# A change to a kernel

A Trainium2 kernel in Tile. Each change is traced through the code before it is run; then its result is given, and at the end why.

## The inputs

From the reference program:

~~~python
D_MODEL = 1024
BATCH = 1
SEQ = 512
DEPTH = 1
RET_HEADS = 4
RET_QK_DIM = 128
RET_V_DIM = 256
RET_CHUNK = 128
RET_QK_WIDTH = RET_HEADS * RET_QK_DIM
RET_V_WIDTH = RET_HEADS * RET_V_DIM
ROPE_BASE = 10000.0
SGU_GROUPS = 4
SGU_GROUP_DIM = 256
SGU_CHUNK = 128
SGU_WIDTH = SGU_GROUPS * SGU_GROUP_DIM
IN_WIDTHS = (RET_QK_WIDTH, RET_QK_WIDTH, RET_V_WIDTH, RET_V_WIDTH, SGU_WIDTH, SGU_WIDTH, D_MODEL, D_MODEL)
IN_WIDTH = 7168
IN_SPLITS = (512, 1024, 2048, 3072, 4096, 5120, 6144)
PEER_HEADS = 8
PEER_N_KEYS = 128
PEER_N_EXPERTS = PEER_N_KEYS * PEER_N_KEYS
PEER_KEY_DIM = 256
PEER_HALF = PEER_KEY_DIM // 2
PEER_TOPK = 16
PEER_TOKEN_BLOCK = 128
N_MOD = 6
EPS = 1e-6
kernel_name = "hybrid_retention_sgu_peer_block"
_first_inputs = setup_inputs
_narrow_inputs = setup_inputs
~~~

The reference program's inputs, by name, type and shape:

~~~text
x: float32 [1, 512, 1024]
c: float32 [1, 1024]
w_ada: float32 [1, 1024, 6144]
b_ada: float32 [1, 6144]
norm1_g: float32 [1, 1024]
w_in: float32 [1, 1024, 7168]
ret_gn_g: float32 [1, 1024]
sgu_ln_g: float32 [1, 1024]
sgu_ln_b: float32 [1, 1024]
sgu_w: float32 [1, 4, 128, 128]
sgu_b: float32 [1, 4, 128]
w_ret_out: float32 [1, 1024, 1024]
w_sgu_out: float32 [1, 1024, 1024]
w_out: float32 [1, 1024, 1024]
norm2_g: float32 [1, 1024]
peer_w_q: float32 [1, 1024, 2048]
peer_sub_keys: float32 [1, 8, 2, 128, 128]
peer_u: float32 [1, 16384, 1024]
peer_v: float32 [1, 16384, 1024]
final_g: float32 [1024]
~~~

## The kernel

This version passes the check below. Parts that the changes do not touch are left out, as marked.

~~~python
from contextlib import ExitStack
import numpy as np
import concourse.bass as bass
import concourse.tile as tile
from concourse import mybir
from concourse._compat import with_exitstack
from concourse.masks import make_identity
F32 = mybir.dt.float32
F32R = mybir.dt.float32r
F16 = mybir.dt.float16
BF16 = mybir.dt.bfloat16
I32 = mybir.dt.int32
U32 = mybir.dt.uint32
AF = mybir.ActivationFunctionType
OP = mybir.AluOpType
AX = mybir.AxisListType
S, D = 512, 1024
NT = S // 128
ND = D // 128
H = 4
# ... lines 21 to 28 stand in the diff
TB = 32
TO = 16
GSC = 2.0 ** 14
GPU = 0.75
LA = 2
PRE = 4
RAMP = 0.5
class Stream:
    def __init__(self, nc, pool):
        self.nc, self.pool, self.units = nc, pool, []
        self.ra, self.sa = 5, 3
        self.nd = self.ns = self.ng = 0
        self.raw, self.hl = {}, {}
    def add(self, ap, prep=None):
        self.units.append((ap, prep))
    def dma(self, upto):
        while self.nd < min(upto, len(self.units)):
            t = self.pool.tile([128, 1024], F32, name="raw", tag="raw", bufs=5)
# ... lines 47 to 54 left out
    def split(self, upto):
        while self.ns < min(upto, len(self.units)):
# ... lines 57 to 60 left out
            h = self.pool.tile([128, 1024], F32R, name="wh", tag="wh", bufs=4)
            l = self.pool.tile([128, 1024], F32R, name="wl", tag="wl", bufs=4)
            self.nc.scalar.copy(h, r)
# ... lines 64 to 66 left out
            self.hl[k] = (h, l)
            self.ns += 1
    def get(self):
        k = self.ng
        self.ng += 1
        self.dma(k + self.ra)
        self.split(k + self.sa)
        self.split(k + 1)
        return self.hl.pop(k)
def plan():
    steps, bq, dq, pend = [], [], [], []
    t = {"P": 0.0, "V": 0.0, "n": 0, "credit": 0.0, "go": False}
    def ahead():
        while pend and pend[0][0] <= t["P"]:
            _, st, c = pend.pop(0)
            steps.append(st)
# ... lines 83 to 89 stand in the diff
    def pump():
        while (bq or dq) and t["V"] <= t["P"] + 6.0:
            if t["credit"] >= 1.0:
                t["credit"] -= 1.0
                steps.append(("gather",))
                t["V"] += 1.3
                continue
            st, c, after = (bq or dq).pop(0)
            while len(pend) > 1:
                steps.append(pend[0][1])
                t["P"] = max(t["P"], pend[0][0]) + pend[0][2]
                pend.pop(0)
            steps.append(st)
            if st[0] == "gstart":
                t["go"] = True
            t["V"] = max(t["V"], t["P"] - 2.0) + c
            if after is not None:
                pend.append((t["V"] + 1.0, after[0], after[1]))
    def score(hp):
        steps.append(("score", hp))
        t["P"] += 0.9
        dq.append((("st1", hp), 3.2, None))
        if hp % 2:
            dq.append((("st2", hp // 2), 3.4, None))
        if hp % 4 == 3:
            bq.append((("bst1", hp // 4), 4.2, None))
            bq.append((("bst2", hp // 4), 2.4, None))
    ahead()
    ahead()
    steps.append(("chainB",))
    ahead()
    for g in range(4):
        for u in range(4):
            if g and u:
                score(4 * (g - 1) + u)
            steps.append(("q", g, u))
            t["P"] += 5.2
            t["V"] += 1.15
            if g and not u:
                score(4 * (g - 1))
            pump()
    for u in range(4):
        score(12 + u)
    bq.append((("blist", 0), 4.0, None))
    bq.append((("blist", 1), 3.4, None))
    bq.append((("blist", 2), 4.2, None))
    bq.append((("gstart",), 0.0, None))
# ... lines 137 to 143 stand in the diff
    while bq or dq:
        pump()
        if bq or dq:
            ahead()
    while pend:
        ahead()
    for _ in range(t["n"] % 2):
        ahead()
    return steps, t["n"]
@with_exitstack
def block_kernel(ctx: ExitStack, tc: tile.TileContext, a, out, dbg=None):
    nc = tc.nc
    V, A, P, T = nc.vector, nc.scalar, nc.gpsimd, nc.tensor
    def pool(name, bufs=1, side=None, space=None):
        kw = {} if space is None else {"space": space}
        return tc.tile_pool(name=name, bufs=bufs, side=side, reuse_waits="tile", **kw) if space is None \
            else tc.tile_pool(name=name, bufs=bufs, **kw)
    def dump(name, ap, slot=None):
        if dbg is not None and name in dbg:
            nc.sync.dma_start(dbg[name] if slot is None else dbg[name][slot], ap)
    psum = ctx.enter_context(pool("psum", bufs=8, space=bass.MemoryType.PSUM))
    cp = ctx.enter_context(pool("cp"))
    dr = ctx.enter_context(pool("dr", space=bass.MemoryType.DRAM))
# ... lines 167 to 174 left out
    def rsqrt(p, dst, src, n, mul, tag):
# ... lines 176 to 178 left out
        A.activation(w, src, AF.Sqrt, scale=mul, bias=epsb)
        V.tensor_scalar(m, src, mul, EPS, op0=OP.mult, op1=OP.add)
# ... lines 181 to 186 left out
        V.tensor_scalar(w, w, -0.5, 1.5, op0=OP.mult, op1=OP.add)
        V.tensor_tensor(dst, w, r, op=OP.mult)
    wt = ctx.enter_context(pool("wt"))
    big_p = ctx.enter_context(pool("big"))
    tmp2 = ctx.enter_context(pool("tmp2"))
    tmp_cm = pool("tmp"); tmp = tmp_cm.__enter__()
    def big(shape, dt, name):
        return big_p.tile(shape, dt, name=name, tag="big", bufs=6)
# ... lines 195 to 205 left out
    def ada_dma(k, where=None, eng=None):
        ada_raw[k] = []
        for h in range(2):
            t = where[:, h] if where is not None else tmp.tile([128, 4, 256], F32, name="ada", tag="ada", bufs=4)
            (eng or P).dma_start(t, a["w_ada"][k, h])
            ada_raw[k].append(t)
    def ada_acc(k):
        acc = [tmp.tile([128, 256], F32, name="acc%d" % h, tag="acc", bufs=4) for h in range(2)]
        raw = ada_raw.pop(k)
        for j in range(4):
            for h in range(2):
                kc = 4 * h + j
                if j == 0:
                    A.activation(acc[h], raw[h][:, j, :], AF.Copy, scale=cT[:, kc:kc + 1])
                else:
                    V.scalar_tensor_tensor(acc[h], raw[h][:, j, :], cT[:, kc:kc + 1], acc[h], op0=OP.mult, op1=OP.add)
        V.tensor_tensor(acc[0], acc[0], acc[1], op=OP.add)
        return acc[0]
    mod = cp.tile([128, 4, 8], F32, name="mod")
    def ada_sum(acc, which, d, gcol):
        ps = bank()
        for s in range(2):
            T.matmul(ps[:, s:s + 1], acc[:, s * 128:(s + 1) * 128], ones[:, 0:1], start=True, stop=True)
        b = mod[:, 2 * which:2 * which + 2, d]
        V.tensor_tensor(b, ps[:, 0:2], cols[:, gcol + 1:gcol + 3, d], op=OP.add)
        V.tensor_scalar(mod[:, 2 * which + 1, d:d + 1], mod[:, 2 * which + 1, d:d + 1], 1.0, cols[:, gcol, d:d + 1],
                        op0=OP.add, op1=OP.mult)
    gates = cp.tile([128, 2, D], F32, name="gates")
    def gate_sum(acc, which, q):
        ps = bank()
        T.matmul(ps[:, 0:256], ones, acc, start=True, stop=True)
        g = gates[:, which, q * 256:(q + 1) * 256]
        V.tensor_tensor(g, ps[:, 0:256], g, op=OP.add)
    GQ, GK, GV, GG, GU, GSV, GA, GB = 0, 1, 2, 4, 6, 8, 10, 12
    ws = Stream(nc, wt)
    def add_group(w, g):
        for u in range(4):
            ws.add(w[g, u])
    def add_two(w, prep=None):
        for u in range(4):
            for g in range(2):
                ws.add(w[g, u], None if prep is None else (lambda r, g=g: prep(r, g)))
# ... lines 248 to 257 left out
    def gate_prep(r, g):
        V.tensor_tensor(r.rearrange("p (a n) -> p a n", a=2), r.rearrange("p (a n) -> p a n", a=2),
                        gates[:, 0:1, g * 512:(g + 1) * 512].to_broadcast([128, 2, 512]), op=OP.mult)
    add_two(a["w_out"], gate_prep)
    steps, NAH = plan()
    NCH = 128
    items = []
    ia, jf = 0, NAH
    while ia < NAH or jf < NCH:
        if jf < NCH and (jf < NAH + PRE or (jf - NAH - PRE) * (NAH - 6) < ia * (NCH - NAH - PRE)):
            items.append((jf, True))
            jf += 1
        else:
            items.append((ia, False))
            ia += 1
    for st in steps:
        if st[0] == "U":
            ws.add(a["uT"][st[1]])
        elif st[0] == "q":
            ws.add(a["w_q"][st[1], st[2]])
    for i in range(PRE):
        ws.add(a["uT"][items[i][0]])
    for i in range(NCH):
        if PRE <= i + LA < NCH and items[i + LA][1]:
            ws.add(a["uT"][items[i + LA][0]])
        ws.add(a["v"][items[i][0] * 128:(items[i][0] + 1) * 128, :])
    def unit_mm(mode, u, wH, wL, sH, sL, targets, dds=(0, 1)):
        wH = wH.rearrange("p (a n) -> p a n", a=2)
        wL = wL.rearrange("p (a n) -> p a n", a=2)
        for ps, b in targets:
            ab = slice(b * 128, (b + 1) * 128)
            for dd in dds:
                d = 2 * u + dd
                st, sp = (d == 0), (d == 7)
                if mode == "nat":
                    T.matmul(ps, sH[:, d, ab], wH[:, dd, :], start=st, stop=False)
                    T.matmul(ps, sH[:, d, ab], wL[:, dd, :], start=False, stop=False)
                    T.matmul(ps, sL[:, d, ab], wH[:, dd, :], start=False, stop=sp)
                else:
                    T.matmul(ps, wH[:, dd, ab], sH[:, d, :], start=st, stop=False)
                    T.matmul(ps, wH[:, dd, ab], sL[:, d, :], start=False, stop=False)
                    T.matmul(ps, wL[:, dd, ab], sH[:, d, :], start=False, stop=sp)
# ... lines 300 to 308 left out
        for ps, b in banks:
            evict(b, ps)
    xn = big([128, NT, D], F32, "xn")
    stage = [big([128, 2, 2, 4, 256], F32, "stage") for _ in range(3)]
# ... lines 313 to 327 left out
    for t in range(NT):
        scr = tmp2.tile([128, D], BF16, name="scr4", tag="t2", bufs=5)
        A.activation(scr, xn[:, t, :], AF.Square, accum_out=ss[:, t:t + 1])
    rsqrt(cp, rs, ss, NT, 1.0 / D, "rq")
# ... lines 332 to 336 left out
    hH = big([128, ND, S], F32R, "hH")
    hL = big([128, ND, S], F32R, "hL")
# ... lines 339 to 341 left out
    def xT(d):
        ps = bank()
        for t in range(NT):
            T.transpose(ps[:, t * 128:(t + 1) * 128], xn[:, t, d * 128:(d + 1) * 128], ident)
        return ps
    def to_hT(d, ps):
        w = tmp2.tile([128, S], F32, name="ht", tag="t2", bufs=5)
        A.activation(w, ps, AF.Identity, bias=mod[:, 0, d:d + 1], scale=mod[:, 1, d:d + 1])
        A.copy(hH[:, d, :], w)
        V.tensor_tensor(hL[:, d, :], w, hH[:, d, :].bitcast(F32), op=OP.subtract)
    def ev_sv(g):
        def f(b, ps):
            A.activation(svg[:, b, g * 512:(g + 1) * 512], ps, AF.Gelu)
        return f
    warm = bank()
    def warm_up(n):
        for _ in range(n):
            T.matmul(warm[:, 0:128], ones, ident, start=True, stop=True)
# ... lines 360 to 362 left out
    def st_a(d):
        if d < ND:
            accd[d] = ada_acc(d) if d else acc0
    def st_b(d):
        if d < ND:
            ada_sum(accd.pop(d), 0, d, 0)
            pss[d] = xT(d)
    def st_c(d):
        if d < ND:
# ... lines 372 to 379 left out
    for d in range(ND):
# ... lines 381 to 397 left out
    lnr = big([128, 2, D], F32, "lnr")
    svg = big([128, NT, D], F32, "svg")
    nc.sync.dma_start(lnr[:, 0, :], a["ln_g"].to_broadcast([128, D]))
    nc.sync.dma_start(lnr[:, 1, :], a["ln_b"].to_broadcast([128, D]))
    nc.sync.dma_start(rope, a["rope"])
    nc.sync.dma_start(wsT, a["wsT"])
    nc.sync.dma_start(bsb, a["sgu_b"].to_broadcast([128, 512]).rearrange("p (g t) -> p g t", g=4))
    nc.sync.dma_start(gates[:, 0, :], a["b_ada"][2:3, :].to_broadcast([128, D]))
    nc.sync.dma_start(gates[:, 1, :], a["b_ada"][5:6, :].to_broadcast([128, D]))
    ws.dma(12)
    for g in range(4):
        P.affine_select(wsT[:, g, :], wsT[:, g, :], pattern=[[1, 128]], compare_op=OP.is_ge, fill=0.0,
# ... lines 410 to 415 left out
    for ps, b in banks0:
        ev_sv(0)(b, ps)
    for ps, b in banks1:
# ... lines 419 to 421 left out
    def ada_bg():
        if ada_wait:
            k, acc = ada_wait.pop()
            if k < 12:
                gate_sum(acc, 0, k - 8)
            elif k < 20:
                ada_sum(acc, 1, k - 12, 3)
            else:
                gate_sum(acc, 1, k - 20)
# ... lines 431 to 434 left out
        ada_wait.append((k, ada_acc(k)))
# ... lines 436 to 441 left out
    def ln_stats():
        for t in range(NT):
            st = tmp.tile([128, 2, 6], F32, name="st", tag="st", bufs=2)
            for i in range(2):
                V.bn_stats(st[:, i, :], svg[:, t, i * 512:(i + 1) * 512])
            V.bn_aggr(mv[:, t, :], st)
        rsqrt(cp, lrs, mv[:, :, 1], NT, 1.0, "rq")
    def ln_apply(t):
        v = svg[:, t, :]
        V.scalar_tensor_tensor(v, v, mv[:, t, 0:1], lnr[:, 0, :], op0=OP.subtract, op1=OP.mult)
        V.scalar_tensor_tensor(v, v, lrs[:, t:t + 1], lnr[:, 1, :], op0=OP.mult, op1=OP.add)
    qk = big([128, 2, H, S], F32, "qk")
    def ev_rope(w):
        def f(b, ps):
            x = ps.rearrange("p (h d) -> p h d", h=H)
            x1, x2 = x[:, :, 0:64], x[:, :, 64:128]
            cb = rope[:, b, 0:1, :].to_broadcast([128, H, 64])
            sb = rope[:, b, 1:2, :].to_broadcast([128, H, 64])
            r = tmp2.tile([128, H, 128], F32, name="rr", tag="t2", bufs=5)
            u = tmp.tile([128, H, 64], F32, name="ru", tag="ru", bufs=2)
# ... lines 462 to 464 left out
            u = tmp.tile([128, H, 64], F32, name="ru", tag="ru", bufs=2)
            V.tensor_tensor(r[:, :, 64:128], x1, sb, op=OP.mult)
            V.tensor_tensor(u, x2, cb, op=OP.mult)
            V.tensor_tensor(r[:, :, 64:128], r[:, :, 64:128], u, op=OP.add)
            pend.append((w, b, r))
        return f
    pend = []
    def rope_tr():
        w, b, r = pend.pop(0)
        ps = bank()
        for h in range(H):
            T.transpose(ps[:, h * 128:(h + 1) * 128], r[:, h, :], ident)
        A.copy(qk[:, w, :, b * 128:(b + 1) * 128], ps.rearrange("p (h t) -> p h t", h=H))
    yH = yL = None
    mixed = {}
    def mix(cc):
        g = cc // 2
        ps = bank()
        for t in range(NT):
            T.matmul(ps[:, t * 128:(t + 1) * 128], svg[:, t, cc * 128:(cc + 1) * 128], wsT[:, g, :],
                     start=True, stop=True)
        m = tmp2.tile([128, NT, 128], F32, name="mx", tag="t2", bufs=5)
        V.tensor_tensor(m, ps.rearrange("p (n t) -> p n t", n=NT), bsb[:, g:g + 1, :].to_broadcast([128, NT, 128]),
                        op=OP.add)
        mixed[cc] = m
    def split_y(cc):
        m = mixed.pop(cc).rearrange("p n t -> p (n t)")
        A.copy(yH[:, cc, :], m)
        V.tensor_tensor(yL[:, cc, :], m, yH[:, cc, :].bitcast(F32), op=OP.subtract)
    def ev_u(g):
        def f(b, ps):
            cc = 4 * g + b
            u = tmp2.tile([128, S], F32, name="ug", tag="t2", bufs=5)
            A.activation(u, ps, AF.Gelu)
# ... lines 499 to 508 left out
    yH = big([128, ND, S], F32R, "yH")
    yL = big([128, ND, S], F32R, "yL")
# ... lines 511 to 519 left out
    brb = big([128, ND, S], F32, "brb")
# ... lines 521 to 535 left out
    def dec_load(h):
        dec[h] = tmp.tile([128, S], F32, name="dec", tag="dec", bufs=2)
        P.dma_start(dec[h], a["decay"][h])
    def scores(h):
        p = tmp.tile([128, 1024], F32, name="PT", tag="ada", bufs=4)
        p2 = tmp.tile([128, 256], F32, name="PT2", tag="pt2", bufs=3)
        PT[h] = [p[:, 0:512], p[:, 512:896], p2, p[:, 896:1024]]
        for j in range(NT):
            n = (NT - j) * 128
            ps = bank()
            T.matmul(ps[:, :n], qk[:, 1, h, j * 128:(j + 1) * 128], qk[:, 0, h, j * 128:S], start=True, stop=True)
# ... lines 547 to 551 left out
    v = big([128, NT, D], F32, "v")
    def ev_v(g):
        def f(b, ps):
            A.copy(v[:, b, g * 512:(g + 1) * 512], ps)
        return f
    z = big([128, NT, D], F32, "z")
    hmv = cp.tile([128, NT, H, 2], F32, name="hmv")
    hrs = cp.tile([128, NT, H], F32, name="hrs")
    def pv(i, hp):
        ps = bank()
        for hh in range(2):
            h = 2 * hp + hh
            for j in range(i + 1):
                T.matmul(ps[:, hh * 256:(hh + 1) * 256], PT[h][j][:, (i - j) * 128:(i - j + 1) * 128],
                         v[:, j, h * 256:(h + 1) * 256], start=(j == 0), stop=(j == i))
        A.copy(z[:, i, hp * 512:(hp + 1) * 512], ps)
        for hh in range(2):
            st = tmp.tile([128, 2, 6], F32, name="st", tag="st", bufs=2)
            V.bn_stats(st[:, 0, :], ps[:, hh * 256:(hh + 1) * 256])
            V.bn_aggr(hmv[:, i, 2 * hp + hh, :], st[:, 0, :])
# ... lines 572 to 584 left out
    def ev_g(g):
        def f(b, ps):
            s_ = tmp2.tile([128, 512], F32, name="sg", tag="t2", bufs=5)
# ... lines 588 to 591 left out
    def zT(cc):
        ps = bank()
        for t in range(NT):
            T.transpose(ps[:, t * 128:(t + 1) * 128], z[:, t, cc * 128:(cc + 1) * 128], ident)
# ... lines 596 to 607 left out
    zH = big([128, ND, S], F32R, "zH")
    zL = big([128, ND, S], F32R, "zL")
    sga = None
    def ev_ga(g):
        def f(b, ps):
            nonlocal sga
            if sga is None:
                sga = big([128, ND, S], F32, "sga")
# ... lines 616 to 621 left out
    mH = big([128, ND, S], F32R, "mH")
    mL = big([128, ND, S], F32R, "mL")
    def ev_ret(g):
        def f(b, ps):
            dm = 4 * g + b
            w = tmp2.tile([128, S], F32, name="mg", tag="t2", bufs=5)
            V.tensor_tensor(w, ps, sga[:, dm, :], op=OP.mult)
            V.tensor_tensor(w, w, brb[:, dm, :], op=OP.add)
            A.copy(mH[:, dm, :], w)
# ... lines 631 to 635 left out
    dump("gates", gates)
    dump("mod", mod)
    tmp_cm.__exit__(None, None, None)
    kp = ctx.enter_context(pool("kp", side="right"))
    tk_cm = pool("tk", side="right"); tkp = tk_cm.__enter__()
    x2 = big([128, NT, D], F32, "x2")
    xn2 = big([128, NT, D], F32, "xn2")
    x2d = dr.tile([NT, 128, D], F32, name="x2d")
    for t in range(NT):
        P.dma_start(x2[:, t, :], a["x"][t * 128:(t + 1) * 128, :])
    ss2 = kp.tile([128, NT], F32, name="ss2")
    rs2 = kp.tile([128, NT], F32, name="rs2")
    bk = [[bank() for _ in range(4)] for _ in range(2)]
    last = []
    for u in range(4):
        for g in range(2):
# ... lines 652 to 656 left out
            else:
                last.append((u, g, w))
    def x2_mm(t):
        for u, g, w in last:
            unit_mm("nat", u, w[0], w[1], mH, mL, [(bk[g][t], t)])
    def x2_tile(t):
        for g in range(2):
            xx = x2[:, t, g * 512:(g + 1) * 512]
            V.tensor_tensor(xx, bk[g][t], xx, op=OP.add)
        P.dma_start(x2d[t], x2[:, t, :])
        A.activation(xn2[:, t, :], x2[:, t, :], AF.Square, accum_out=ss2[:, t:t + 1])
    def xn2_tile(t):
        rsqrt(kp, rs2[:, t:t + 1], ss2[:, t:t + 1], 1, 1.0 / D, "r2")
        V.tensor_scalar(xn2[:, t, 0:512], x2[:, t, 0:512], rs2[:, t:t + 1], None, op0=OP.mult)
        A.activation(xn2[:, t, 512:1024], x2[:, t, 512:1024], AF.Copy, scale=rs2[:, t:t + 1])
# ... lines 672 to 677 stand in the diff
        for q in range(2):
            ps = bank()
            pq.append(ps)
            for i in range(4):
                d = 4 * q + i
                T.transpose(ps[:, i * 128:(i + 1) * 128], xn2[:, t, d * 128:(d + 1) * 128], ident)
        for q in range(2):
            for i in range(4):
                d = 4 * q + i
                pi = pq[q][:, i * 128:(i + 1) * 128]
                if q:
                    V.tensor_scalar(w[:, d, :], pi, mod[:, 3, d:d + 1], mod[:, 2, d:d + 1], op0=OP.mult, op1=OP.add)
                else:
                    A.activation(w[:, d, :], pi, AF.Identity, bias=mod[:, 2, d:d + 1], scale=mod[:, 3, d:d + 1])
    def h2_split(t):
        ts = slice(t * 128, (t + 1) * 128)
        w = x2[:, t, :].rearrange("p (d t) -> p d t", d=ND)
        for q in range(2):
# ... lines 696 to 707 stand in the diff
    for t in range(NA):
        x2_mm(t + 1)
        if t < NA - 1:
            x2_tile(t + 1)
            h2_tile(t)
            xn2_tile(t + 1)
            h2_split(t)
        else:
            ws.split(ws.ng + 1)
            h2_tile(t)
            h2_split(t)
            ws.split(ws.ng + 2)
            x2_tile(t + 1)
            xn2_tile(t + 1)
    ws.sa = 3
    def chain_b():
        h2_tile(NA)
        h2_split(NA)
    sd = dr.tile([NAH // 2, 128, 2, TA], F32, name="sd")
    sp_t = [None]
    def u_mm(parts=((0, TA),)):
        h, l = ws.get()
        h = h.rearrange("p (d k) -> p d k", d=ND)
        l = l.rearrange("p (d k) -> p d k", d=ND)
# ... lines 732 to 743 stand in the diff
        if c % 2 == 1:
            P.dma_start(sd[c // 2], sp_t[0])
    keysT, qp = None, None
    MV = tkp.tile([128, NT, NHP, K], F32, name="MV")
    MI = tkp.tile([128, NT, NHP, K], U32, name="MI")
    CT = tkp.tile([128, NT, PH, K], F32, name="CT")
    CI = tkp.tile([128, NT, PH, K], U32, name="CI")
    s_b = None
    def top16(sets):
        for v_, i_, x, wk in sets:
            V.max(v_[:, 0:8], x)
# ... lines 755 to 762 left out
    def stage1(sets):
        top16([(MV[:, t, hp, :], MI[:, t, hp, :], x, tkp.tile([128, 128], F32, name="wk", tag="wk", bufs=4))
               for t, hp, x in sets])
    def stage2(sets):
        r = []
        for t, h in sets:
            c = tkp.tile([128, CAND], F32, name="cand", tag="cand", bufs=3)
            wk = tkp.tile([128, CAND], F32, name="cwk", tag="cwk", bufs=3)
            s1, s2 = MV[:, t, 2 * h, :], MV[:, t, 2 * h + 1, :]
            V.tensor_scalar(c[:, 0:16], s2, s1[:, 0:1], None, op0=OP.add)
            V.tensor_tensor(c[:, 16:72].rearrange("p (r c) -> p r c", c=8),
                            s1[:, 1:8].rearrange("p (r o) -> p r o", o=1).to_broadcast([128, 7, 8]),
                            s2[:, 0:8].rearrange("p (o c) -> p o c", o=1).to_broadcast([128, 7, 8]), op=OP.add)
            V.tensor_scalar(c[:, 72:CAND], s1[:, 8:16], s2[:, 0:1], None, op0=OP.add)
            r.append((CT[:, t, h, :], CI[:, t, h, :], c, wk))
        top16(r)
    qn, qs, s_a = [0], {}, {}
    def q_unit(g, u):
        nonlocal qbanks
# ... lines 782 to 784 left out
        unit_mm("tr", u, w[0], w[1], h2H, h2L, qbanks)
        if u == 3:
            for ps, b in qbanks:
                q = qp[:, (qn[0] % 4) * 512:(qn[0] % 4 + 1) * 512]
                qn[0] += 1
                A.copy(q, ps)
                qs[4 * g + b] = q
    qbanks = None
    def score(hp):
        q = qs.pop(hp)
        ps = bank()
# ... lines 796 to 811 stand in the diff
        n = len(tiles)
        t0 = tiles[0]
        w = n * NJ
        ii = qp[:, 0:w].bitcast(I32)
        pf, fi, u = (qp[:, i * st:i * st + w] for i in range(1, 4))
        ib = qp[:, 4 * st:4 * st + w].bitcast(BF16).rearrange("p (h w j) -> p h w j", w=2, j=K)
        sm = qp[:, 5 * st:5 * st + n * PH]
        def v3(x):
            return x.rearrange("p (h j) -> p h j", j=K)
        x = CT[:, t0:t0 + n].rearrange("p t h j -> p (t h) j")
        gv = v3(g)
        A.copy(pf, CI[:, t0:t0 + n].rearrange("p t h j -> p (t h j)"))
        V.tensor_tensor(gv, x, x[:, :, 0:1].to_broadcast([128, n * PH, K]), op=OP.subtract)
        A.activation(g, g, AF.Exp)
        V.tensor_scalar(ii, pf, 8.0, 8.0, op0=OP.max, op1=OP.subtract)
        V.tensor_scalar(ii, ii, 3, None, op0=OP.arith_shift_right)
        V.tensor_copy(fi, ii)
        V.tensor_scalar(u, fi, 1.0, 8.0, op0=OP.min, op1=OP.mult)
        V.scalar_tensor_tensor(pf, fi, -8.0, pf, op0=OP.mult, op1=OP.add)
        V.tensor_reduce(sm, gv, axis=AX.X, op=OP.add)
        V.tensor_tensor(pf, pf, u, op=OP.subtract)
        V.reciprocal(sm, sm)
        V.scalar_tensor_tensor(u, fi, 8.0, pf, op0=OP.is_ge, op1=OP.mult)
        V.tensor_tensor(ib[:, :, 0, :], v3(fi), v3(u), op=OP.add)
        V.tensor_tensor(ib[:, :, 1, :], v3(pf), v3(u), op=OP.subtract)
        V.tensor_tensor(gv, gv, sm.rearrange("p (h o) -> p h o", o=1).to_broadcast([128, n * PH, K]), op=OP.mult)
        return ib.rearrange("p h w j -> p (h w j)")
    def resolve_a(t, ib, lt):
        e = lt[:, 0:2048].bitcast(BF16).rearrange("p (i q) -> p i q", i=K)
        mx = lt[:, 2048:4096].bitcast(BF16)
        A.copy(mx.rearrange("p (i q j) -> p i q j", i=K, j=K),
               MI[:, t].rearrange("p q (i o) -> p i q o", o=1).to_broadcast([128, K, NHP, K]))
        for i in range(K):
            V.tensor_scalar(e[:, i, :], ib, float(i), None, op0=OP.is_equal)
    def resolve_b(lt, k1, k2):
        e = lt[:, 0:2048].bitcast(BF16).rearrange("p (i q) -> p i q", i=K)
        mx = lt[:, 2048:4096].bitcast(BF16)
        ef = e.rearrange("p i q -> p (i q)")
        V.tensor_tensor(ef, ef, mx, op=OP.mult)
        n = 2 * NJ * K // 2
        while n > 2 * NJ:
            V.tensor_tensor(ef[:, 0:n], ef[:, 0:n], ef[:, n:2 * n], op=OP.add)
            n //= 2
        ev = e.rearrange("p i (h w j) -> p i h w j", w=2, j=K)
        for w, dst in ((0, k1), (1, k2)):
            V.tensor_tensor(dst.rearrange("p (h j) -> p h j", h=PH), ev[:, 0, :, w, :], ev[:, 1, :, w, :], op=OP.add)
    gA = ibA = None
    kk = {}
    def soft():
        nonlocal gA, ibA
        gA = qp[:, 2624:2624 + NA * NJ]
        ibA = prep(range(NA), gA, 512)
    def lists(t, part):
        if part == 0:
            resolve_a(t, ibA[:, t * 2 * NJ:(t + 1) * 2 * NJ], lt)
            return
# ... lines 868 to 873 stand in the diff
    def lists_t(t):
# ... lines 875 to 881 stand in the diff
        gl = qp[:, o + 192:o + 256].bitcast(F16)
# ... lines 883 to 892 stand in the diff
        kf = keysT.rearrange("p a n -> p (a n)")
        if part == 0:
            ibB = prep([NA], gB, 128)
            return
        if part == 1:
            resolve_a(NA, ibB, kf)
            return
        k1, k2 = qp[:, 768:896], qp[:, 896:1024]
        resolve_b(kf, k1, k2)
        V.scalar_tensor_tensor(k1, k1, 128.0, k2, op0=OP.mult, op1=OP.add)
        V.tensor_copy(E_IDX, k1)
    NB = TA // TB
    wd = dr.tile([32, 128, NB, 4, TB], F32, name="wd")
    OH, stg = {}, {}
    ohA = ohB = None
    def w_setup():
        nonlocal ohB, IX, KX, K2, GX
        ohB = big([128, 8192], F16, "ohB")
        IX = ohB[:, 4096:6144].rearrange("p (a n) -> p a n", a=32)
        KX = ohB[:, 6144:6144 + 4 * TA].rearrange("p (t f) -> p t f", f=4)
        K2 = ohB[:, 7680:7680 + TA]
        GX = kp.tile([128, 2, TA, 4], F16, name="GX")
        P.iota(IX.rearrange("p a (t f) -> p a t f", f=4), pattern=[[4, 32], [0, TO], [1, 4]], base=0,
               channel_multiplier=0, allow_small_or_imprecise_dtypes=True)
    IX = KX = K2 = None
    K2X = {}
    def k2_wide(b):
        if b < TA // TO:
            K2X[b] = wx.tile([128, TO, 128], F16, name="k2x", tag="k2x", bufs=2)
            A.copy(K2X[b], K2[:, b * TO:(b + 1) * TO].rearrange("p (t o) -> p t o", o=1).to_broadcast([128, TO, 128]))
    def onehots(b):
        ts = slice(b * TO, (b + 1) * TO)
        def bc(x):
            return x.rearrange("p (o t) f -> p o (t f)", o=1).to_broadcast([128, 32, TO * 4])
# ... lines 927 to 931 left out
        V.tensor_tensor(Al, bc(KX[:, ts, :]), IX, op=OP.is_equal)
        V.tensor_tensor(B_, K2X.pop(b), IN.rearrange("p (o n) -> p o n", o=1).to_broadcast([128, TO, 128]),
                        op=OP.is_equal)
        V.tensor_tensor(Ah, Al, bc(GX[:, 0, ts, :]), op=OP.mult)
        V.tensor_tensor(Al, Al, bc(GX[:, 1, ts, :]), op=OP.mult)
        OH[b] = [B_] + [x.rearrange("p a (t f) -> p a t f", f=4) for x in (Ah, Al)]
    def wmm(b):
# ... lines 939 to 942 left out
        for q in range(TO // 4):
            ps = bank()
            for i in range(4):
                t = 4 * q + i
                o = ps[:, i * 128:(i + 1) * 128]
                T.matmul(o, B_[:, t, :], Ah[:, :, t, :], start=True, stop=False)
                T.matmul(o, B_[:, t, :], Al[:, :, t, :], start=False, stop=True)
            A.activation(stg[s][:, :, r + 4 * q:r + 4 * q + 4].rearrange("p k t -> p t k"),
                         ps.rearrange("p (t k) -> p t k", t=4), AF.Copy, scale=1.0 / GSC)
        if r + TO == TB:
# ... lines 953 to 982 stand in the diff
            ahead(st[1])
        elif k == "chainB":
            chain_b()
            keysT = big([128, 2 * NHP, 128], F32, "keysT")
            P.dma_start(keysT[:, :NHP, :], a["keysT"])
            s_b = keysT[:, NHP:, :]
            qp = big([128, 4096], F32, "qp")
            lt = big([128, 4096], F32, "lt")
            w_setup()
        elif k == "q":
            q_unit(st[1], st[2])
        elif k == "score":
            score(st[1])
        elif k == "st1":
            s = s_a.pop(st[1])
            stage1([(t, st[1], s[:, t, :]) for t in range(NA)])
        elif k == "st2":
            stage2([(t, st[1]) for t in range(NA)])
        elif k == "soft":
            soft()
        elif k == "list":
            lists(st[1], st[2])
        elif k == "listT":
            lists_t(st[1])
        elif k == "bst1":
            stage1([(NA, 4 * st[1] + i, s_b[:, 4 * st[1] + i, :]) for i in range(4)])
        elif k == "bst2":
            stage2([(NA, 2 * st[1]), (NA, 2 * st[1] + 1)])
        elif k == "blist":
            b_lists(st[1])
        elif k == "gstart":
            gw = big([128, 4, D], F32, "gw")
            gring = [gw[:, i, :] for i in range(4)]
            for _ in range(4):
                gather()
        elif k == "wstart":
# ... lines 1019 to 1023 left out
            gring = [wx.tile([128, D], F32, name="gw%d" % i) for i in range(3)]
            k2_wide(0)
        elif k == "oh":
            onehots(st[1])
        elif k == "gather":
            consume()
            while ng[0] - ng[1] < len(gring):
                gather()
        elif k == "wmm":
            wmm(st[1])
    dump("h2B", h2B)
    dump("wd", wd)
    while ng[1] < ng[0]:
        consume()
    wx_cm.__exit__(None, None, None)
# ... lines 1039 to 1046 stand in the diff
    nw = {False: 0, True: 0}
    def w_load(q):
        wq_t[q] = wq_r[q[0]][:, nw[q[0]] % 2]
        nw[q[0]] += 1
        nc.sync.dma_start(wq_t[q], wd[q[1]])
    def s_load(pr):
        s_t[pr] = kp.tile([128, 2, TA], F32, name="sp2", tag="spl", bufs=2)
        nc.sync.dma_start(s_t[pr], sd[pr])
# ... lines 1055 to 1086 stand in the diff
    loads = []
    seen = set()
    for i, (c, f) in enumerate(items):
        for key, fn in (() if f else ((("s", c // 2), lambda c=c: s_load(c // 2)),)) + \
                ((("w", f, c // 4), lambda c=c, f=f: w_load((f, c // 4))),):
            if key not in seen:
                seen.add(key)
                loads.append((i, fn))
    lp = [0]
    def load_upto(i):
        while lp[0] < len(loads) and loads[lp[0]][0] <= i:
            loads[lp[0]][1]()
            lp[0] += 1
    def do_u(i):
        if i < NCH and items[i][1]:
            ps = u_mm()
            g = mn.tile([128, TA], F32, name="gs", tag="gs", bufs=PRE)
            A.activation(g, ps[:, :TA], AF.Gelu)
            gs_t[items[i][0]] = g
    x3 = fo = None
    ss3 = mn.tile([128, NT], F32, name="ss3")
    ss4 = mn.tile([128, 1], F32, name="ss4")
    rs3 = mn.tile([128, NT], F32, name="rs3")
    def fin_load():
        nonlocal x3, fo
        x3 = big([128, NT, D], F32, "x3")
        fo = big([128, NT, D], F32, "fo")
        P.dma_start(x3[:, NA, :], x2d[NA])
        P.dma_start(fo[:, NA, :], a["final_g"].to_broadcast([128, D]))
    HV = [slice(0, 512), slice(512, 1024)]
# ... lines 1117 to 1122 stand in the diff
            V.tensor_tensor(w[e], accs[2 * t + e], gates[:, 1, HV[e]], op=OP.mult)
        for e in range(2):
            V.tensor_tensor(x3[:, t, HV[e]], x3[:, t, HV[e]], w[e], op=OP.add)
        sq(t, slice(0, D), ss3[:, t:t + 1])
        V.tensor_tensor(fo[:, t, :], x3[:, t, :], fo[:, NA, :], op=OP.mult)
    def fin(t):
        rsqrt(mn, rs3[:, t:t + 1], ss3[:, t:t + 1], 1, 1.0 / D, "r3")
        A.activation(fo[:, t, :], fo[:, t, :], AF.Copy, scale=rs3[:, t:t + 1])
        nc.sync.dma_start(out[t * 128:(t + 1) * 128, :], fo[:, t, :])
    def res_half(t, e):
        w = tmp2.tile([128, 512], F32, name="fw", tag="t2", bufs=5)
        V.tensor_tensor(w, accs[2 * t + e], gates[:, 1, HV[e]], op=OP.mult)
        V.tensor_tensor(x3[:, t, HV[e]], x3[:, t, HV[e]], w, op=OP.add)
        sq(t, HV[e], ss3[:, t:t + 1] if e == 0 else ss4)
    def fin_half(t):
        for e in range(2):
            V.tensor_tensor(fo[:, t, HV[e]], x3[:, t, HV[e]], fo[:, NA, HV[e]], op=OP.mult)
        V.tensor_tensor(ss4, ss4, ss3[:, t:t + 1], op=OP.add)
        rsqrt(mn, rs3[:, t:t + 1], ss4, 1, 1.0 / D, "r3")
        ts = slice(t * 128, (t + 1) * 128)
        V.tensor_scalar(fo[:, t, HV[0]], fo[:, t, HV[0]], rs3[:, t:t + 1], None, op0=OP.mult)
        A.activation(fo[:, t, HV[1]], fo[:, t, HV[1]], AF.Copy, scale=rs3[:, t:t + 1])
        for e in range(2):
            nc.sync.dma_start(out[ts, HV[e]], fo[:, t, HV[e]])
    def fin_b(k):
        x, w = x3[:, NA, :] if k else None, fo[:, 0, :] if k else None
        if k == 0:
            fin_load()
        elif k == 3:
            A.activation(dummy, ones[:, 0:1], AF.Sqrt)
            P.tensor_tensor(w, accB, gates[:, 1, :], op=OP.mult)
            P.tensor_tensor(x, x, w, op=OP.add)
        elif k == 5:
            sq(NA, slice(0, D), ss3[:, NA:NT])
        elif k == 6:
            rsqrt(mn, rs3[:, NA:NT], ss3[:, NA:NT], 1, 1.0 / D, "r3")
        elif k == 7:
            A.activation(x, x, AF.Copy, scale=rs3[:, NA:NT])
            P.tensor_tensor(x, x, fo[:, NA, :], op=OP.mult)
            P.dma_start(out[NA * 128:, :], x)
    for i in range(PRE):
        do_u(i)
    load_upto(LA + 1)
    accs = [bank("acc%d" % i) for i in range(6)]
    gathers(0)
    for i in range(LA):
# ... lines 1169 to 1175 stand in the diff
    assert not any(f for _, f in items[-LAST - LA:])
    for i in range(NCH - LAST):
        if i == NCH - LAST - 1:
            ws.sa = 4
        if i + LA >= PRE:
            do_u(i + LA)
        v_mm(i, range(NA), ws.get(), at.pop(items[i][0]))
        load_upto(i + LA + 2)
# ... lines 1184 to 1190 stand in the diff
    for i in range(NCH - LAST, NCH):
        fin_l.append((i, ws.get(), at.pop(items[i][0])))
        if i == NCH - LAST:
            for t in range(NA):
                nc.sync.dma_start(x3[:, t, :], x2d[t])
        load_upto(i + LA + 2)
        if i + LA < NCH:
# ... lines 1198 to 1209 stand in the diff
        res_half(NA - 1, e)
    fin_half(NA - 1)
def _constants():
    half = 64
    inv = (10000.0 ** (-(np.arange(half, dtype=np.float64) * 2.0 / 128))).astype(np.float32)
    ang = (np.arange(S, dtype=np.float32)[:, None] * inv[None, :]).astype(np.float32).astype(np.float64)
    rope = np.stack([np.cos(ang), np.sin(ang)], 1).astype(np.float32)
    rope = rope.reshape(NT, 128, 2, half).transpose(1, 0, 2, 3)
    lg = np.log(1.0 - 2.0 ** (-5.0 - np.arange(H, dtype=np.float64)))
    x = np.arange(S)[None, :] - np.arange(128)[:, None]
    decay = np.where(x[None] >= 0, np.exp(lg[:, None, None] * np.maximum(x, 0)[None]), 0.0) * 128.0 ** -0.5
    return np.ascontiguousarray(rope), np.ascontiguousarray(decay.astype(np.float32))
def layout(i):
# ... lines 1223 to 1226 left out
    def col(v):
        return v.reshape(8, 128).T
# ... lines 1229 to 1259 left out
def kernel(**inputs):
# ... lines 1261 to 1266 left out
    out = nc.dram_tensor("out_0_dram", (S, D), F32, kind="ExternalOutput").ap()
# ... lines 1268 to 1270 left out
    return r.results[0]["out_0_dram"].reshape(1, S, D)
~~~

## The check

Each version is built for the chip and then run in the instruction-level simulator with its race detector on. The run must end, and the outputs must be finite and agree with the reference within bounds. A version can fail by a data race, a semaphore race, a deadlock, NaN or inf, wrong values, a read of memory that it has not written, or a refusal by the build. The simulator fills memory that was never written with NaN and refuses most reads of bytes that still belong to an earlier tile. Tile gives a tile its slot at its first write; tiles of one tag take their slots in the order in which the code first writes them, while other ready work may be reordered; a deadlock over slots is found when the kernel is built.

## Change 1, to the kernel above

~~~diff
--- before.py
+++ after.py
@@ -21,8 +21,10 @@
 PH = 8
 NHP = 2 * PH
 K = 16
-TA = 384
-NA = TA // 128
+NA = 3
+TP = 128 * NA
+HC = 64
+TA = TP - HC
 EPS = 1e-6
 CAND = 16 + 7 * 8 + 8
 NEG = -3.0e38
@@ -83,7 +85,7 @@
             t["P"] += c
         steps.append(("U", t["n"]))
         t["n"] += 1
-        t["P"] += 4.05
+        t["P"] += 3.5
         t["V"] += 1.15
         if t["go"]:
             t["credit"] += GPU
@@ -137,7 +139,7 @@
     dq.append((("soft",), 4.0, None))
     for i in range(NA):
         dq.append((("list", i, 0), 3.4, None))
-        dq.append((("list", i, 1), 4.2, (("listT", i), 0.8)))
+        dq.append((("list", i, 1), 4.2 if i else 4.8, (("listT", i), 0.8)))
     dq.append((("wstart",), 0.0, None))
     for b in range(TA // TO):
         dq.append((("oh", b), 4.6, (("wmm", b), 1.8)))
@@ -672,6 +674,7 @@
     h2H = big([128, ND, S], F32R, "h2H")
     h2L = big([128, ND, S], F32R, "h2L")
     h2B = kp.tile([128, D], F32, name="h2B")
+    h2d = dr.tile([HC, D], F32, name="h2d")
     def h2_tile(t):
         w = x2[:, t, :].rearrange("p (d t) -> p d t", d=ND)
         pq = []
@@ -696,12 +699,17 @@
             dq = slice(4 * q, 4 * q + 4)
             A.copy(h2H[:, dq, ts], w[:, dq, :])
             V.tensor_tensor(h2L[:, dq, ts], w[:, dq, :], h2H[:, dq, ts].bitcast(F32), op=OP.subtract)
-        if t == NA:
+        if t in (0, NA):
             for q in range(2):
                 ps = bank()
                 for i in range(4):
                     T.transpose(ps[:, i * 128:(i + 1) * 128], w[:, 4 * q + i, :], ident)
-                A.copy(h2B[:, q * 512:(q + 1) * 512], ps)
+                if t:
+                    A.copy(h2B[:, q * 512:(q + 1) * 512], ps)
+                else:
+                    hc = tmp2.tile([128, 512], F32, name="hc", tag="t2", bufs=5)
+                    A.copy(hc[:HC, :], ps[:HC, :])
+                    P.dma_start(h2d[:, q * 512:(q + 1) * 512], hc[:HC, :])
     x2_mm(0)
     x2_tile(0)
     xn2_tile(0)
@@ -732,12 +740,13 @@
         ps = bank()
         for p, q in parts:
             for d in range(ND):
-                T.matmul(ps[:, p:q], h[:, d, :], h2H[:, d, p:q], start=(d == 0), stop=False)
-                T.matmul(ps[:, p:q], h[:, d, :], h2L[:, d, p:q], start=False, stop=False)
-                T.matmul(ps[:, p:q], l[:, d, :], h2H[:, d, p:q], start=False, stop=(d == ND - 1))
+                cs = slice(HC + p, HC + q)
+                T.matmul(ps[:, p:q], h[:, d, :], h2H[:, d, cs], start=(d == 0), stop=False)
+                T.matmul(ps[:, p:q], h[:, d, :], h2L[:, d, cs], start=False, stop=False)
+                T.matmul(ps[:, p:q], l[:, d, :], h2H[:, d, cs], start=False, stop=(d == ND - 1))
         return ps
     def ahead(c):
-        ps = u_mm(((0, 256), (256, TA)) if c == 0 else ((0, TA),))
+        ps = u_mm(((0, 192), (192, TA)) if c == 0 else ((0, TA),))
         if c % 2 == 0:
             sp_t[0] = kp.tile([128, 2, TA], F32, name="spl", tag="spl", bufs=2)
         A.activation(sp_t[0][:, c % 2, :], ps[:, :TA], AF.Gelu)
@@ -796,16 +805,19 @@
         for t in range(NT):
             T.matmul(ps[:, t * 128:(t + 1) * 128], q[:, t * 128:(t + 1) * 128], keysT[:, hp, :], start=True, stop=True)
         i = hp % 15
-        s = (qp[:, 2048 + i * TA:2048 + (i + 1) * TA] if i < 5 else lt[:, (i - 5) * TA:(i - 4) * TA])
+        s = (qp[:, 2048 + i * TP:2048 + (i + 1) * TP] if i < 5 else lt[:, (i - 5) * TP:(i - 4) * TP])
         s = s.rearrange("p (t n) -> p t n", t=NA)
-        A.copy(s, ps[:, :TA].rearrange("p (t n) -> p t n", t=NA))
-        A.copy(s_b[:, hp, :], ps[:, TA:S])
+        A.copy(s, ps[:, :TP].rearrange("p (t n) -> p t n", t=NA))
+        A.copy(s_b[:, hp, :], ps[:, TP:S])
         s_a[hp] = s
     NJ = PH * K
     IN = kp.tile([128, 128], F16, name="IN")
     P.iota(IN, pattern=[[1, 128]], base=0, channel_multiplier=0, allow_small_or_imprecise_dtypes=True)
     E_IDX = kp.tile([128, NJ], U32, name="eidx")
     gB = kp.tile([128, NJ], F32, name="gB")
+    HJ = NJ // 2
+    EC_IDX = kp.tile([128, HJ], U32, name="ecidx")
+    gC = kp.tile([128, HJ], F32, name="gC")
     GX = None
     lt = None
     def prep(tiles, g, st):
@@ -868,6 +880,15 @@
         o = 3072 + (t % 2) * 256
         kk[t] = (qp[:, o:o + 128], qp[:, o + 128:o + 256])
         resolve_b(lt, *kk[t])
+        if t == 0:
+            kc = lt[:HC, 0:NJ]
+            ec = lt[:HC, NJ:2 * NJ].bitcast(U32)
+            V.scalar_tensor_tensor(kc, kk[t][0][:HC], 128.0, kk[t][1][:HC], op0=OP.mult, op1=OP.add)
+            V.tensor_copy(ec, kc)
+            A.copy(EC_IDX[:HC, :], ec[:, :HJ])
+            P.dma_start(EC_IDX[HC:, :], ec[:, HJ:])
+            A.copy(gC[:HC, :], gA[:HC, 0:HJ])
+            P.dma_start(gC[HC:, :], gA[:HC, HJ:NJ])
         dump("k1", kk[t][0], t)
         dump("k2", kk[t][1], t)
         dump("g", gA[:, t * NJ:(t + 1) * NJ], t)
@@ -875,7 +896,9 @@
         ps = bank()
         for i, w in enumerate(kk.pop(t) + (gA[:, t * NJ:(t + 1) * NJ],)):
             T.transpose(ps[:, i * 128:(i + 1) * 128], w, ident)
-        ts = slice(t * 128, (t + 1) * 128)
+        f = 0 if t else HC
+        n = 128 - f
+        ts = slice(t * 128 + f - HC, (t + 1) * 128 - HC)
         o = 3584 + (t % 2) * 256
         gt = qp[:, o:o + 128]
         gh = qp[:, o + 128:o + 192].bitcast(F16)
@@ -883,10 +906,12 @@
         A.activation(gt, ps[:, 256:384], AF.Copy, scale=GSC)
         A.copy(gh, gt)
         P.tensor_tensor(gl, gt, gh, op=OP.subtract)
-        A.copy(KX[:, ts, :], ps[:, 0:128].rearrange("p (t o) -> p t o", o=1).to_broadcast([128, 128, 4]))
-        A.copy(K2[:, ts], ps[:, 128:256])
-        A.copy(GX[:, 0, ts, :], gh.rearrange("p (t o) -> p t o", o=1).to_broadcast([128, 128, 4]))
-        A.copy(GX[:, 1, ts, :], gl.rearrange("p (t o) -> p t o", o=1).to_broadcast([128, 128, 4]))
+        def wide(x):
+            return x[:, f:128].rearrange("p (t o) -> p t o", o=1).to_broadcast([128, n, 4])
+        A.copy(KX[:, ts, :], wide(ps[:, 0:128]))
+        A.copy(K2[:, ts], ps[:, 128 + f:256])
+        A.copy(GX[:, 0, ts, :], wide(gh))
+        A.copy(GX[:, 1, ts, :], wide(gl))
     ibB = None
     def b_lists(part):
         nonlocal ibB
@@ -953,30 +978,38 @@
             P.dma_start(wd[:, :, s].rearrange("q k f t -> k q f t"), stg.pop(s).rearrange("p (q f) t -> p q f t", f=4))
     wx = None
     dots = kp.tile([128, NJ], F32, name="dots")
+    dotC = kp.tile([128, HJ], F32, name="dotC")
+    NGT = 2 * NJ + 2 * HJ
+    def seg(i):
+        if i < 2 * NJ:
+            return ("u", "v")[i // NJ], i % NJ, E_IDX, (h2B, dots, gB, accB, NJ)
+        i -= 2 * NJ
+        return ("u", "v")[i // HJ], i % HJ, EC_IDX, (h2C, dotC, gC, accC, HJ)
+    accB = accC = h2C = None
     gt_t, gring, ng, gi = {}, [], [0, 0], [0]
     def gather():
         i = ng[0]
         ng[0] += 1
-        if i >= 2 * NJ:
+        if i >= NGT:
             return
         r = gring[gi[0] % len(gring)]
         gi[0] += 1
-        j = i % NJ
-        P.indirect_dma_start(out=r, out_offset=None, in_=a["u"] if i < NJ else a["v"],
-                             in_offset=bass.IndirectOffsetOnAxis(ap=E_IDX[:, j:j + 1], axis=0))
+        tab, j, ix, _ = seg(i)
+        P.indirect_dma_start(out=r, out_offset=None, in_=a[tab],
+                             in_offset=bass.IndirectOffsetOnAxis(ap=ix[:, j:j + 1], axis=0))
         gt_t[i] = r
     def consume():
         i = ng[1]
         ng[1] += 1
         r = gt_t.pop(i)
-        j = i % NJ
-        if i < NJ:
-            V.scalar_tensor_tensor(r, r, 1.0, h2B, op0=OP.mult, op1=OP.mult, accum_out=dots[:, j:j + 1])
-            if j == NJ - 1:
-                A.activation(cB, dots, AF.Gelu)
-                V.tensor_tensor(cB, cB, gB, op=OP.mult)
+        tab, j, _, (hx, dt, gx, acc, nj) = seg(i)
+        if tab == "u":
+            V.scalar_tensor_tensor(r, r, 1.0, hx, op0=OP.mult, op1=OP.mult, accum_out=dt[:, j:j + 1])
+            if j == nj - 1:
+                A.activation(dt, dt, AF.Gelu)
+                V.tensor_tensor(dt, dt, gx, op=OP.mult)
         else:
-            V.scalar_tensor_tensor(accB, r, cB[:, j:j + 1], accB, op0=OP.mult, op1=OP.add)
+            V.scalar_tensor_tensor(acc, r, dt[:, j:j + 1], acc, op0=OP.mult, op1=OP.add)
     for st in steps:
         k = st[0]
         if k == "U":
@@ -1039,8 +1072,10 @@
     mn = ctx.enter_context(pool("mn"))
     wq_f = [big([128, 4096], F32, "wqb") for _ in range(2)]
     wq_r = {f: wq_f[f][:, :8 * TA].rearrange("p (r b f t) -> p r b f t", r=2, b=NB, f=4) for f in (False, True)}
-    accB = wq_f[0][:, 8 * TA:8 * TA + D]
-    cB = mn.tile([128, NJ], F32, name="cB")
+    accB, accC = (wq_f[f][:, 8 * TA:8 * TA + D] for f in (False, True))
+    h2C = mn.tile([128, D], F32, name="h2C")
+    for f in (0, HC):
+        nc.sync.dma_start(h2C[f:f + HC, :], h2d)
     gr = [big([128, 4, D], F32, "gr") for _ in range(2)]
     NG = 8
     wq_t, s_t, gs_t, at = {}, {}, {}, {}
@@ -1055,32 +1090,41 @@
     def a_make(c, isfull, between=None):
         g = gs_t.pop(c) if isfull else s_t[c // 2][:, c % 2, :]
         w = mn.tile([128, TA], F32, name="aw", tag="aw", bufs=2)
-        h = mn.tile([128, TA], F32R, name="ah", tag="ah", bufs=4)
-        l = mn.tile([128, TA], F32R, name="al", tag="al", bufs=4)
+        hl = mn.tile([128, 2 * TA + HC], F32R, name="ah", tag="ah", bufs=4)
+        h, l = hl[:, 0:TA], hl[:, TA + HC:]
         V.tensor_tensor(w.rearrange("p (b t) -> p b t", t=TB), g.rearrange("p (b t) -> p b t", t=TB),
                         wq_t[isfull, c // 4][:, :, c % 4, :], op=OP.mult)
         A.copy(h, w)
+        A.copy(hl[:, TA:TA + HC], w[:, 0:HC])
         if between is not None:
             between()
         V.tensor_tensor(l, w, h.bitcast(F32), op=OP.subtract)
-        at[c] = (h, l)
+        at[c] = hl
     accs = None
     def v_mm(i, tiles, vhl, hl, halves=(0, 1)):
-        (h, l), (vh, vl) = hl, vhl
+        vh, vl = vhl
         st, sp = (i == 0), (i == NCH - 1)
         for t in tiles:
-            ts = slice(t * 128, (t + 1) * 128)
-            for x, y, s0, s1 in ((h, vh, st, False), (h, vl, False, False), (l, vh, False, sp)):
+            if t == 0:
+                x = hl[:, TA:TA + 128]
+                runs = ((x, vh, st, False), (x, vl, False, sp))
+            else:
+                o = HC + (t - 1) * 128
+                h, l = hl[:, o:o + 128], hl[:, TA + HC + o:TA + HC + o + 128]
+                runs = ((h, vh, st, False), (h, vl, False, False), (l, vh, False, sp))
+            for x, y, s0, s1 in runs:
                 for e in halves:
-                    T.matmul(accs[2 * t + e], x[:, ts], y[:, e * 512:(e + 1) * 512], start=s0, stop=s1)
+                    T.matmul(accs[2 * t + e], x, y[:, e * 512:(e + 1) * 512], start=s0, stop=s1)
     V.memset(accB, 0.0)
+    V.memset(accB, 0.0)
+    V.memset(accC, 0.0)
     cap = [2.0]
     def gathers(n):
         cap[0] = min(cap[0] + RAMP, NG - 1)
-        while ng[0] < min(2 * NJ, ng[1] + int(cap[0])):
+        while ng[0] < min(NGT, ng[1] + int(cap[0])):
             gather()
         for _ in range(n):
-            if ng[1] < 2 * NJ:
+            if ng[1] < NGT:
                 consume()
                 gather()
     gring = [gr[i // 4][:, i % 4, :] for i in range(NG)]
@@ -1117,6 +1161,22 @@
     def sq(t, es, dst):
         scr = tmp2.tile([128, D], BF16, name="scr4", tag="t2", bufs=5)
         A.activation(scr[:, es], x3[:, t, es], AF.Square, accum_out=dst)
+    part = None
+    def half_b():
+        nonlocal part
+        part = gr[1][:, 0:2, :]
+        P.dma_start(part[:HC, 1, :], accC[HC:, :])
+    def half_a():
+        for e in range(2):
+            A.copy(part[:, 0, HV[e]], accs[e])
+        nc.sync.dma_start(part[HC:, 1, :], part[:HC, 0, :])
+        A.copy(part[:HC, 0, :], accC[:HC, :])
+    def half_res():
+        V.tensor_tensor(part[:, 0, :], part[:, 0, :], part[:, 1, :], op=OP.add)
+        V.tensor_tensor(part[:, 0, :], part[:, 0, :], gates[:, 1, :], op=OP.mult)
+        V.tensor_tensor(x3[:, 0, :], x3[:, 0, :], part[:, 0, :], op=OP.add)
+        sq(0, slice(0, D), ss3[:, 0:1])
+        V.tensor_tensor(fo[:, 0, :], x3[:, 0, :], fo[:, NA, :], op=OP.mult)
     def res(t):
         w = [tmp2.tile([128, 512], F32, name="fw", tag="t2", bufs=5) for _ in range(2)]
         for e in range(2):
@@ -1169,7 +1229,7 @@
         a_make(*items[i])
     LAST = 4
     done = 0.0
-    left = 2 * NJ - ng[1]
+    left = NGT - ng[1]
     cost = [1 + (PRE <= i + LA and items[i + LA][1]) for i in range(NCH - LAST)]
     per = left / (sum(cost) - 4)
     since = 0
@@ -1184,7 +1244,7 @@
         n = int(done + cost[i] * per) - int(done)
         done += cost[i] * per
         a_make(*items[i + LA], between=lambda: gathers(n))
-        if ng[1] == 2 * NJ:
+        if ng[1] >= 2 * NJ + 8:
             fin_b(since)
             since += 1
     fin_l = []
@@ -1198,12 +1258,18 @@
             a_make(*items[i + LA])
         fin_b(since)
         since += 1
-    assert since > 7
+    assert since > 7 and ng[1] == NGT
+    half_b()
     for t in range(NA - 1):
         for i, vhl, hl in fin_l:
             v_mm(i, (t,), vhl, hl)
+        if t == 0:
+            half_a()
+            continue
         res(t)
         fin(t)
+        half_res()
+        fin(0)
     for e in range(2):
         for i, vhl, hl in fin_l:
             v_mm(i, (NA - 1,), vhl, hl, (e,))
~~~

### Trace

1. Hunks in order.
   - Constants: `TA` becomes 320, `TP` is 384.
   - `plan` costs change.
   - A new DRAM tile `h2d` appears, and `h2_split(0)` transposes back through two banks and two `t2` tiles.
   - `u_mm` reads columns `HC+p:HC+q`.
   - `score` uses `TP`. `EC_IDX` and `gC` are new and filled in `lists(0,1)`.
   - `lists_t` has a shifted slice.
   - `seg`/`gather`/`consume` cover 384 gathers, with `dotC`, `accC`, `h2C`.
   - `a_make` packs one `hl` tile, and `v_mm` treats tile 0 specially.
   - `half_b`, `half_a` and `half_res` use `gr[1]`. The `fin_b` threshold and the tail order change.

2. Sizes with `TA`=320. `NB`=10 and `TA // TO`=20, so two `oh` blocks fill each `TB`. `KX` spans 6144:7424 and `K2` 7680:8000 in `ohB`. `8 * TA`=2560 equals 2*10*4*32, so `wq_r` rearranges cleanly. `accB` and `accC` take 2560:3584 of a 4096 tile and miss the weight ring. Shapes close.

3. `u_mm`: for `ahead(0)` the parts read h2H 64:256 and 256:384, all from tiles 0 to 2, before `chainB` writes tile 3. Both groups share one bank. The second `start` clears bits only, by the Trainium skill's PSUM page, and the first group is already complete. The output is 320 fp32, below 512.

4. Does `h2_split(0)` run out of banks? `bk` holds eight. `x2_tile(0)` and `x2_tile(1)` precede it in the code and free four, and `h2_tile(0)` takes two. The split's two extra banks wait only for earlier evictions or for the pair it follows. The remaining `bk` banks already have their slots. No cycle. The `hc` tile is 2048 bytes, the same size as the other `t2` tiles, and leaves by DMA. `w` at that time holds h2 of tile 0 (x2 went to `x2d` earlier), so `h2d` gets rows of tokens 0 to 63.

5. `score`: i=4 ends at qp 2048+5*384=3968, and i=14 ends at lt 3840. Both fit in 4096. The A and B halves still split at 384.

6. `lists(0,1)`: `resolve_b` has finished reading `lt` when `kc` (columns 0:128) and `ec` (128:256) are written. The index is 128*k1+k2, below 16384, exact in fp32 even through `A.copy` between U32 tiles. Partitions 0:64 of `EC_IDX` take lists 0:64, partitions 64:128 take lists 64:128 of the same tokens. `gC` follows the same order. The next `resolve_a` overwrites `lt`, and `resolve_a(1)` waits for the DMA because Tile tracks tile accesses. Every byte of both tiles is written before gather 256.

7. `lists_t`: t=0 gives f=64, n=64, ts=0:64; t=1 gives 64:192; t=2 gives 192:320. `wide` yields [128, n, 4]; `ps[:, 128 + f:256]` is n wide. All 320 columns of `KX`, `K2` and `GX` are covered.

8. Gather indices: 0..127 are u with `E_IDX`, 128..255 v, 256..319 u with `EC_IDX`, 320..383 v. During the steps loop `accB` is None; is consume ever past 127 there? After `gstart`, credit is 0.75 per ahead. The remaining V work is about 150 units against a net 1.4 per ahead after about 38 units of P, so some 80 aheads, and about 60 gathers. `accB` is not touched early. In-place Gelu on `dt` follows the last dot and precedes the v consumption; `cB` is nowhere left in the printed lines.

9. `h2C` rows 0:64 and 64:128 both load `h2d`, so dots on both halves use the right token. `accC` is zeroed before any v consumption. The doubled `V.memset(accB, 0.0)` is harmless.

10. `a_make`: hl is 704 wide: h 0:320, copy of h[0:64] at 320:384, l at 384:704. For t=0, `hl[:, 320:448]` is h of tokens 64..127, then l of the same tokens. Rows 0:64 of accs 0 and 1 become h(vh+vl), rows 64:128 become l(vh+vl). For t=1, o=64: h 64:192, l 448:576. For t=2, h 192:320, l 576:704. Flags: first x·vh starts, x·vl stops. `ah` has 4 slots; `fin_l` holds items 124..127, exactly four.

11. Merge: `half_b` puts accC[64:] into part[:64,1]. `half_a` copies accs to part[:,0], moves rows 0:64 into part[64:,1], then overwrites part[:64,0] with accC[:64]. Sum rows 0:64 are both list halves; rows 64:128 are l plus h. Every element is written. The overwrite after the DMA read is a dependency inside one tile. Gathers are finished by then, since consumption is capped and `ng[1] == NGT` is asserted.

12. Does that assert hold? `per = left/(sum(cost)-4)` brings `int(done)` to `left` with four cost units to spare, so 384 is reached. `items` keep the last six as ahead items: a full item is admitted once ia reaches NAH-6, so the slice assertion holds for any NAH. `since` passes 7.

13. Early `fin_load`: at 264 consumed, some 120 gathers remain, about 50 iterations before the end. `big` then holds h2H, h2L, two wqb and two gr: six slots. x3 must wait for the last `do_u` to release h2H. If the P queue held the x3 load in front of later gathers, V consumption, `a_make` and the PE would stop, and h2H would never be released. In the base the threshold fell after the last `do_u`. Does anything let later gathers pass? Slots come at first write and other ready work may be reordered; the remaining gathers write existing `gr` slots, so they are ready. No other `big` tile follows fo. The `t2` tile of `sq(NA, ...)` waits for x3, but no t2 tile is printed later in the main loop. The cycle does not form under scheduling by readiness.

14. Finish values: fin_b(3) reads accB, complete at 256. Its scratch fo[:,0,:] is first rewritten in `half_res`. fo[:,NA,:] still holds final_g. `half_res` and `fin(0)` run after the x3[:,0] load.

15. Space: kp gains 768 bytes and loses about 1024 in GX and 1024 in spl. mn gains 4096 for h2C and loses 512, 1024, 512 and 1024. The net is about 256 bytes less.

16. Weighing: no certain fault remains. The riskiest new access is the x3 load issued while h2H is live; it closes through readiness ordering, with the gathers using slots already held. The forecast is a pass, with a slot deadlock the main residue.

Verdict before the run: it passes the check (chance of passing: 76 in 100).

### Result

The version deadlocked.

~~~text
DeadlockException: Deadlock detected!
Tile x3_13818 (needed by I-13820, InstDMACopy from kernel.py::1158) is waiting for a slot of tag 'big' of pool 'big' (bufs=6); all of that tag's slots are held by gr_10051, gr_10052, h2H_3787, h2L_3788, wqb_10046, wqb_10047.
Tile raw_14102 (needed by I-14103, InstDMACopy from kernel.py::49) is waiting for a slot of tag 'raw' (without tag= or offset=, a tile's tag is its name) of pool 'wt' (bufs=5); all of that tag's slots are held by raw_13897, raw_13940, raw_13976, raw_14009, raw_14057.
If the tiles on a line above must be live at the same time, raise bufs= for their tag or give some of them another tag.
  line 1334, in kernel: with tile.TileContext(nc) as tc:
~~~

## Trying a fix

The message leaves x3 without a slot of `big`: its six slots are held by both gr, both wqb, h2H and h2L. Step 13 lists these but lets readiness clear them; the run refutes that. `if ng[1] >= 2 * NJ + 8:` calls `fin_load` at 264 of 384 gathers, while later `do_u` calls still read h2H and h2L, which therefore cannot be released. The stream behind x3 also stops: the second line has raw waiting on five held raw tiles. A repair can place x3's first write after the last `do_u`. The paced `gathers` reach 384 four cost units before the main loop ends, and the last six items are not full, so testing for `NGT` supplies that order. A larger `bufs` would cost 16384 bytes per partition.

~~~diff
--- before.py
+++ after.py
@@ -1245,5 +1245,5 @@
         done += cost[i] * per
         a_make(*items[i + LA], between=lambda: gathers(n))
-        if ng[1] >= 2 * NJ + 8:
+        if ng[1] == NGT:
             fin_b(since)
             since += 1
~~~

x3 and fo now come after every read of h2H and h2L, so both inherit released slots. The count reaches 384 at i=119, or at i=120 if rounding loses one; with the four tail calls `since` ends at 9 or 8, still above 7. No space is added. The residue is a fault in the half-tile merge or the transposed lists that the deadlock hid, since no values have been computed yet; that risk is moderate. Chance of passing: 85 in 100.

The patched version passed the check.

The patched version passes, so the slot cycle is gone and no fault hidden behind it shows in the check; it was not run on a chip. The patch cures the fault for the check. It gives up the early start that the change gave to `fin_b`, so the finish of tile `NA` no longer begins while gathers of the half lists remain. Guarding `fin_b(since)` by whether `items` still holds a full item for `do_u` would be another place to mend; that was not tried. The 16384 bytes named above are for one added slot. `fin_load` writes both `x3` and `fo`, so keeping the early call by a larger `bufs` would take two.

## Why change 1 failed

The deciding rule is from the statement of the check: Tile gives a tile its slot at its first write. Before the change, `if ng[1] == 2 * NJ:` came true only when the paced gathers were all consumed, after the last `do_u`, and that protected `x3` and `fo`.

The link back from the blocked load is not named by the message. Likely the `P.dma_start` into `x3` holds back the later Pool gathers, and `consume`, `a_make` and `v_mm` stop behind them.

On a chip. The build stops while the instructions are being ordered, so no program exists and nothing reaches a chip.

The trace in hindsight. Step 13 reached the right place and even described the cycle: "If the P queue held the x3 load in front of later gathers". It then closed with "The cycle does not form under scheduling by readiness". That took the permission "may be reordered" as a guarantee that every later gather passes the blocked load, which no printed line establishes; step 16 rested the pass on it.

The distance could be counted. `per` is at most 384/120 = 3.2, and at the first test that holds at least 114 gathers are left, so about 36 cost units or more remain. An iteration costs at most 2, so the call comes about 18 iterations or more too early. The figure "about 50 iterations" in step 13 depends on `ng[1]` at loop start and is only an estimate. The patched version needs no such figure, since its test waits for the full count. The column coverage in step 7 and the `hl` slices in step 10 hold.

To carry over. When a change moves a tile's first write earlier in a full tag, list the slot holders at that point. For each new tile find one holder whose last readers stand before that write in the code, or can be shown not to wait on it. Here `x3` and `fo` needed `h2H` and `h2L` released, while the `gr` and `wqb` tiles could stay live. Do not close the cycle on the scheduler's freedom to reorder.
